# A change to a kernel

A Trainium2 kernel in raw Bass. Each change is traced through the code before it is run; then its result is given, and at the end why.

## The inputs

From the reference program:

~~~python
D_MODEL = 1024
BATCH = 1
SEQ = 256
DEPTH = 2
DEC_BATCH = 8
DEC_SEQ = 8
PAST_LEN = 2048
PAGE_SIZE = 128
N_A_LAYERS = DEPTH // 2
N_B_LAYERS = DEPTH - N_A_LAYERS
D_FF = 2816
CONV_W = 31
N_HEADS = 16
HEAD_DIM = D_MODEL // N_HEADS
N_KV = 4
GROUP = N_HEADS // N_KV
CMP_STRIDE = 16
L_CMP = 2 * CMP_STRIDE
CMP_HID = 128
SEL_BLK = 64
N_SELECT = 16
WINDOW = 512
W_BLK = 128
N_BAND = WINDOW // W_BLK + 1
SEL_QBLK = 16
N_KV_ROWS = 6
N_PAGED = 4
EPS = 1e-6
NEG = -1e30
FORCE = 1e9
F32 = jnp.float32
kernel_name = 'yoco_conformer_conv_nsa_step'
_drawn_inputs = setup_inputs
def setup_inputs(seed: int = 0) -> dict:
    key = jax.random.key(seed)
    ks = jax.random.split(key, 32)
    n_pages = PAST_LEN // PAGE_SIZE
    n_pool = (5 * DEC_BATCH * n_pages) // 4
    wbuf = min(WINDOW, PAST_LEN)
    def nrm(i, shape, scale=1.0):
        return jax.random.normal(ks[i], shape, F32) * scale
    page_table = jax.random.permutation(ks[3], n_pool)[:DEC_BATCH * n_pages]
    page_table = page_table.reshape(DEC_BATCH, n_pages).astype(jnp.int32)
    return {
        'x_prompt': nrm(0, (BATCH, SEQ, D_MODEL)),
        'x_sample': nrm(1, (DEC_BATCH, DEC_SEQ, D_MODEL)),
        'cache_kv': nrm(2, (n_pool, PAGE_SIZE, N_PAGED, N_KV, HEAD_DIM)),
        'page_table': page_table,
        'state_kv_win': nrm(4, (DEC_BATCH, wbuf, N_KV_ROWS - N_PAGED, N_KV, HEAD_DIM)),
        'state_conv': nrm(5, (N_A_LAYERS, DEC_BATCH, CONV_W - 1, D_MODEL), 0.5),
        'norm_g': 1.0 + nrm(6, (DEPTH, 3, D_MODEL), 0.02),
        'w_ff_in': nrm(7, (DEPTH, 2, D_MODEL, 2 * D_FF), D_MODEL ** -0.5),
        'w_ff_out': nrm(8, (DEPTH, 2, D_FF, D_MODEL), D_FF ** -0.5),
        'w_pw1': nrm(9, (N_A_LAYERS, D_MODEL, 2 * D_MODEL), D_MODEL ** -0.5),
        'w_dw': nrm(10, (N_A_LAYERS, CONV_W, D_MODEL), CONV_W ** -0.5),
        'b_dw': nrm(11, (N_A_LAYERS, D_MODEL), 0.01),
        'ln_g': 1.0 + nrm(12, (N_A_LAYERS, D_MODEL), 0.02),
        'ln_b': nrm(13, (N_A_LAYERS, D_MODEL), 0.01),
        'w_pw2': nrm(14, (N_A_LAYERS, D_MODEL, D_MODEL), D_MODEL ** -0.5),
        'g_kv': 1.0 + nrm(15, (D_MODEL,), 0.02),
        'w_kv': nrm(16, (D_MODEL, N_KV_ROWS * N_KV * HEAD_DIM), D_MODEL ** -0.5),
        'w_cmp1': nrm(17, (2, L_CMP, HEAD_DIM, CMP_HID), (L_CMP * HEAD_DIM) ** -0.5),
        'b_cmp1': nrm(18, (2, CMP_HID), 0.01),
        'w_cmp2': nrm(19, (2, CMP_HID, HEAD_DIM), CMP_HID ** -0.5),
        'b_cmp2': nrm(20, (2, HEAD_DIM), 0.01),
        'pe_cmp': nrm(21, (2, L_CMP, HEAD_DIM), 0.1),
        'w_qg': nrm(22, (N_B_LAYERS, D_MODEL, N_HEADS * HEAD_DIM + 3 * N_HEADS), D_MODEL ** -0.5),
        'w_o': nrm(23, (N_B_LAYERS, N_HEADS * HEAD_DIM, D_MODEL), (N_HEADS * HEAD_DIM) ** -0.5),
        'g_final': 1.0 + nrm(24, (D_MODEL,), 0.02),
    }
def setup_inputs(seed=0):
    import zlib
    import numpy as np
    out = dict(_drawn_inputs(seed))
    spreads = {}
    factors = {'b_dw': 4.247,
     'ln_g': 4.234,
     'ln_b': 8.0,
     'g_kv': 8.276,
     'b_cmp1': 59.328,
     'b_cmp2': 35.039,
     'g_final': 8.031,
     'pe_cmp': 6.192}
    for name, (base, spread) in spreads.items():
        noise = np.random.default_rng([zlib.crc32(name.encode()), seed]).standard_normal(out[name].shape)
        drawn = base * np.exp(spread * noise) if base else spread * noise
        out[name] = __import__('jax').numpy.asarray(drawn.astype(out[name].dtype))
    for name, factor in factors.items():
        out[name] = (out[name] * factor).astype(out[name].dtype)
    return out
~~~

## The kernel

This version passes the check below. Parts that the changes do not touch are left out, as marked.

~~~python
from contextlib import ExitStack
import numpy as np
import concourse.bass as bass
from concourse import mybir
from concourse.alu_op_type import AluOpType as ALU
ACT = mybir.ActivationFunctionType
F32 = mybir.dt.float32
F32R = mybir.dt.float32r
I32 = mybir.dt.int32
AX_X = mybir.AxisListType.X
P = 128
D = 1024
KT = D // P
SEQ = 256
NB = 8
NQ = 8
TS = NB * NQ
T = SEQ + TS
# ... lines 19 to 22 left out
NKV = 4
# ... lines 24 to 27 left out
NPAGE = 16
PAST = NPAGE * PAGE
NPOOL = 160
CS = 16
NCH = PAST // CS
NCP = SEQ // CS
# ... lines 34 to 47 left out
V_NORM, V_KV, V_FINAL, V_BDW, V_LNG, V_LNB = 0, 48, 56, 64, 72, 80
V_B1, V_B2, V_PE, V_ROWS = 88, 90, 91, 123
S_SEL, S_NEW, S_WIN, S_WNEW, S_CMP = 0, PAST, PAST + TS, PAST + TS + WIN, PAST + 2 * TS + WIN
S_COLS = S_CMP + P
CREDIT = 2
# ... lines 53 to 96 left out
class Phase:
# ... lines 98 to 101 left out
        self.end = self.base + n
    def upto(self, i, u, ahead=0):
        return i * 2 + (self.base + 2 * ahead + u + 1)
    def loaded(self, i, ahead=0):
# ... lines 106 to 116 left out
class Seen:
# ... lines 118 to 124 left out
    def wait(self, eng, sem, k=1):
        eng.wait_ge(sem, self.add(sem, k))
def program(nc, ins, outs, where):
    with ExitStack() as ctx:
        def sb(name, *shape, dt=F32):
            return ctx.enter_context(nc.sbuf_tensor(name, list(shape), dt))
        def both(name, n):
            with nc.sbuf_tensor(name + "_f32", [P, n], F32) as f:
                pass
            return f, sb(name + "_f32r", P, n, dt=F32R)
        def sem(name):
            return ctx.enter_context(nc.semaphore(name))
        const = sb("const", P, where["sel_bias"][0])
        xT = sb("xT", P, KT, T)
# ... lines 139 to 145 stand in the diff
        vcp = sb("vcp", NCP, 256)
        rows = sb("rows", P, 2, 6, 256)
        rowsS = sb("rowsS", TS, 6, 256)
        kT = sb("kT", P, 2, 2, T)
        w2 = sb("w2", P, 2, HD)
# ... lines 151 to 160 stand in the diff
        tmp = sb("tmp", P, 4, T)
        ptab = sb("ptab", P, NB, dt=I32)
        ptabf = sb("ptabf", P, NB)
        ptrow = sb("ptrow", 1, P, dt=I32)
        cidx = sb("cidx", P, NB * CS, dt=I32)
        cslot = sb("cslot", P, CS, dt=I32)
        gateP = sb("gateP", P, 2, 48)
        gateS = sb("gateS", P, 3, NB)
        gsig = sb("gsig", NH, 3 * TS)
# ... lines 170 to 173 left out
        PS = [PSA[:, i, :] for i in range(8)]
# ... lines 175 to 177 left out
        ident, meanm = cn("ident"), cn("mean")
# ... lines 179 to 181 left out
        def area(a, at, *shape):
            n = int(np.prod(shape))
            names = "abcd"[:len(shape)]
            return a[:, at:at + n].rearrange(f"p ({' '.join(names)}) -> p {' '.join(names)}",
                                             **dict(zip(names, shape))) if len(shape) > 1 else a[:, at:at + n]
# ... lines 187 to 203 left out
        sq = area(HF, 0, KT, T)
        xin = area(GF, 0, 3, D)
        full = area(GF, 0, KT, FULL_W)
        fullS = full[:, :, PROMPT_W:].rearrange("p k (b r) -> p k b r", b=NB)
        rowsf = rows[:, :, :, :].rearrange("p t c d -> p (t c d)")
        convS = rowsf[0:TS, 0:D]
        convP = rowsf[0:HIST, D:2 * D]
        hist = rowsf[0:120, 0:2 * D].rearrange("p (h d) -> p h d", h=2)
# ... lines 212 to 220 stand in the diff
        STGp = [area(GF, u * 4096, 8, 512) for u in range(2)]
        qT = area(GF, 8192, KT, T)
        w1p = area(GF, 8192 + KT * T, 2, 16, P)
        PT = area(GF, 8192 + KT * T, 23 * P)
        qbd = area(GF, 8192 + KT * T + 23 * P, 2, P)
        selb = area(HF, 0, PAST)
        KTb = area(SF, 0, 2, PAST)
        S = area(SF, 4096, S_COLS)
        KTw = area(SF, 4096 + S_COLS, 2, WIN)
        osb = tmp[:, 0, 0:256]
        ips = tmp[:, 1, 0:P]
        wst = [W[:, u, :].rearrange("p (r c) -> p r c", r=WR) for u in range(2)]
        oP = area(SF, 0, 2, 1024)
        SP_ = area(SF, 4104, 4, 528)
        PTp = area(SF, 4104 + 4 * 528, 2, 5, P)
# ... lines 236 to 242 stand in the diff
            gate_logits gate_sig gate_spread gate_out gate_mul dve_step
            qsl_ready p_scores p_biased p_max p_exp p_scaled p_turned p_PT p_out o_evac oP_turned oP_out
            win_stored attn_in
            kt_turned kt_out0 kt_out1 s_scores s_biased c_max c_exp c_scaled imp_sum imp_sumout imp_ready
            s_max s_exp s_scaled pt_turned pt_out o_ready o_copied o_turned o_out qbd_ready
            selb_loaded ptrow_loaded y_turned y_out pool_step""".split()
        m = {n: sem(n) for n in names}
        slab_loaded = [sem("slab_loaded0"), sem("slab_loaded1")]
        gathered = [sem("gathered0"), sem("gathered1")]
        half_used = [sem("half_used0"), sem("half_used1")]
        K_loaded, V_loaded, K_used, V_used = map(sem, ("K_loaded", "V_loaded", "K_used", "V_used"))
        win_loaded = [sem("win_loaded0"), sem("win_loaded1")]
        win_used = [sem("win_used0"), sem("win_used1")]
        SQ = 2 * KT
        OUTS_DOWN00 = FT + KT
# ... lines 258 to 263 stand in the diff
                with sp.Fori(0, ph.n // 2) as i:
                    for u in range(2):
                        sp.wait_ge(m["lo_ready"], ph.upto(i, u))
                        load(i, u)
            def ffn_up(layer, j):
                wi = ins["w_ff_in"][layer, j].rearrange("(k p) (h n) -> p k h n", p=P, h=2)
                def up(i, u):
                    for h in range(2):
                        sp.dma_start(Wgu[u][RAW][:, :, h, :], wi[:, :, h, bass.ds(i * 256 + u * P, P)]) \
# ... lines 273 to 284 left out
            sp.dma_start(const[:, first], ins["const"][:, first]).then_inc(m["consts_loaded"], 16)
            sp.dma_start(xin[:, 0:2, :], ins["x_prompt"][0].rearrange("(t p) d -> p t d", p=P)) \
              .then_inc(m["x_loaded"], 16)
            sp.dma_start(xin[0:TS, 2, :], ins["x_sample"].rearrange("b t d -> (b t) d")).then_inc(m["x_loaded"], 16)
            def vload(row, n, src):
                sp.dma_start(vr[row:row + n, 0:P], src).then_inc(m["vecs_loaded"], 16)
# ... lines 291 to 296 left out
            for h in range(2):
                sp.dma_start(vr[V_B2:V_B2 + 1, h * HD:h * HD + HD], ins["b_cmp2"][0:1, :]).then_inc(m["vecs_loaded"], 16)
            vload(V_PE, 32, ins["pe_cmp"].rearrange("c (j s) d -> (c j) (s d)", s=2))
            wd = ins["w_dw"][0].rearrange("w (k p) -> (w k) p", p=P)
            for h in range(2):
                sp.dma_start(vr[0:124, P * (h + 1):P * (h + 2)], wd[124 * h:124 * h + 124]) \
                  .then_inc(m["vecs_loaded"], 16)
            ffn_up(0, 0)
            sp.dma_start(const[:, rest], ins["const"][:, rest]).then_inc(m["consts_loaded"], 16)
            pt = ins["page_table"]
            with nc.allow_non_contiguous_dma(reason="a table of 128 numbers"):
                for r in range(PAGE // CS):
                    sp.dma_start(ptab[r:P:PAGE // CS, :], pt.rearrange("b k -> k b")).then_inc(m["ptrow_loaded"], 16)
            sp.dma_start(ptrow[:, :], pt.rearrange("(a b) k -> a (b k)", a=1)).then_inc(m["ptrow_loaded"], 16)
            for h in range(2):
                sp.dma_start(hist[:, h, :], ins["state_conv"][0].rearrange("(h b) r d -> h (b r) d", h=2)[h]) \
                  .then_inc(m["hist_loaded"], 16)
            for c in range(2):
                sp.dma_start(w2[:, c, :], ins["w_cmp2"][c]).then_inc(m["misc_loaded"], 16)
            for g in range(NKV):
                sp.dma_start(b2v[0:1, g * HD:g * HD + HD], ins["b_cmp2"][1:2, :]).then_inc(m["misc_loaded"], 16)
            sp.dma_start(wg[:, :, :], ins["w_qg"][0][:, D:].rearrange("(k p) n -> p k n", p=P)) \
              .then_inc(m["misc_loaded"], 16)
# ... lines 320 to 326 left out
            sp.wait_ge(m["lo_ready"], PH["pw1"].end + CREDIT)
            for c in range(2):
                sp.dma_start(w1[:, c, :, :], ins["w_cmp1"][c].rearrange("(j s) d h -> (s d) j h", s=2)) \
                  .then_inc(m["w1_loaded"], 16)
            sp.wait_ge(m["kv_out"], 2 * NB)
            def wide(src):
                def load(i, u):
                    sp.dma_start(W256[u][RAW], src[:, :, bass.ds(i * 512 + u * 256, 256)]).then_inc(slab_loaded[u], 16)
# ... lines 335 to 340 left out
            def queries(i, u):
                for h in range(2):
                    for g in range(2):
                        sp.dma_start(W256[u][RAW][:, :, h * P + g * HD:h * P + g * HD + HD],
                                     wq[:, :, bass.ds(i * 512 + (g * 256 + (2 * u + h) * HD), HD)]) \
                          .then_inc(slab_loaded[u], 16)
            slabs("q", queries)
            sp.wait_ge(m["kv_stored"], 16)
            sp.wait_ge(m["evac_done"], OUTS_DOWN10 + CREDIT)
            for u in range(2):
                src = outs[2][0].rearrange("(n s) c g d -> n s (c g d)", s=CS)[:, 8 * u:8 * u + 8, 0:512]
# ... lines 352 to 386 stand in the diff
                for q in range(2):
                    for g in range(2):
                        sp.dma_start(W256[u][RAW][g * HD:g * HD + HD, q * NZ:q * NZ + NZ, :],
                                     wo[q, g, :, :, bass.ds(i * 512 + u * 256, 256)]).then_inc(slab_loaded[u], 16)
# ... lines 391 to 393 left out
        def pool_program(pool):
# ... lines 395 to 398 left out
            pool.wait_ge(m["evac_done"], OUTS_DOWN00 + CREDIT)
            pairs = cache.rearrange("n t (h c) g d -> (n t h) (c g d)", h=2)
            with pool.Fori(0, NB) as b:
                for u in range(2):
# ... lines 403 to 406 left out
                    pool.sem_inc(m["passed"], 1)
                    for s in range(8):
                        pool.indirect_dma_start(
                            out=STG[u][:, s, :], out_offset=None, in_=pairs,
                            in_offset=bass.IndirectOffsetOnAxis(ap=cslot[:, 8 * u + s:8 * u + s + 1], axis=0)) \
                            .then_inc(gathered[u], 16)
# ... lines 413 to 417 left out
            pool.dma_start(outs[6][0, 0], convP).then_inc(m["conv_stored"], 16)
            for b in range(NB):
                pool.dma_start(outs[7][0, b, HIST - NQ:, :], convS[b * NQ:b * NQ + NQ, :]) \
                    .then_inc(m["conv_stored"], 16)
            pool.wait_ge(m["evac_done"], OUTS_KV + CREDIT)
            flat = [outs[2][0].rearrange("(t p) c g d -> p t (c g d)", p=P),
                    outs[4][0].rearrange("(t p) c g d -> p t (c g d)", p=P)]
            for o, (c, n), done in zip(flat, ((0, 4), (4, 2)), (m["kv_stored"], m["stored"])):
                pool.dma_start(o, rows[:, :, c:c + n, :].rearrange("p t c d -> p t (c d)")).then_inc(done, 16)
            pool.dma_start(outs[3].rearrange("b t c g d -> (b t) (c g d)"),
                           rowsS[:, 0:4, :].rearrange("p c d -> p (c d)")).then_inc(m["stored"], 16)
            for b in range(NB):
# ... lines 430 to 435 stand in the diff
            pool.wait_ge(m["kv_stored"], 16)
            pool.wait_ge(m["conv_stored"], 16 * (NB + 1))
            pool.wait_ge(m["stored"], 16 * (2 + 2 + NB + 2))
        def pe_program(pe):
            seen = Seen()
            outs_ = [0]
            for s, n in ((m["slab_used"], CREDIT), (K_used, 1), (V_used, 1), (win_used[0], 1), (win_used[1], 1)):
                pe.sem_inc(s, n)
            def product(out, w, x, start, stop):
                pe.matmul(out, w[0], x[0], start=start, stop=False)
                pe.matmul(out, w[0], x[1], start=False, stop=False)
                return pe.matmul(out, w[1], x[0], start=False, stop=stop)
            def slabs(name, work, own_outs=True, first=None):
                ph, o = PH[name], outs_[0]
                def pair_of_slabs(i, first=None):
                    for u in range(2):
                        pe.wait_ge(m["lo_ready"], ph.upto(i, u) + CREDIT)
                        if own_outs:
                            pe.wait_ge(m["evac_done"], i * 2 + (o + u + 1))
                        work(i, u, first if u == 0 else None).then_inc(m["slab_used"], 1)
# ... lines 456 to 475 left out
            def down(name):
                ph, o = PH[name], outs_[0]
                def tile(i, u, gate_rows=None):
                    pe.wait_ge(m["evac_done"], i * 2 + (o + u + 1))
                    for h in range(2):
                        pe.wait_ge(m["lo_ready"], i * 4 + (ph.base + 2 * u + h + 1 + CREDIT))
                        if gate_rows and h:
                            pe.wait_ge(m["evac_done"], gate_rows)
# ... lines 484 to 487 left out
                        mm.then_inc(m["slab_used"], 1)
# ... lines 489 to 503 left out
            def channel_mean(ready):
                seen.wait(pe, *ready)
                pe.matmul(PS[4][:, 0:T], meanm, stat[:, 0, :], start=True, stop=True).then_inc(m["mean_ready"], 1)
            def rows_in():
                n = seen.add(m["h_ready"], KT) - KT
                return lambda k: pe.wait_ge(m["h_ready"], n + k + 1)
            def ffn(name, steps):
                if steps:
# ... lines 512 to 537 stand in the diff
                for g in range(2):
                    mm = pe.matmul(PS[0][g * HD:g * HD + HD, 0:2 * n], w2[:, 0, :], h4[:, g, :, :], start=True, stop=True)
                mm.then_inc(m["kv_ready"], 1)
                pe.wait_ge(m["gelu_ready"], b * 2 + 2)
                for g in range(NKV):
                    pe.matmul(PS[1][0:n, g * HD:g * HD + HD], ones[0:1, 0:n], b2v[0:1, g * HD:g * HD + HD],
                              start=True, stop=False)
                    mm = pe.matmul(PS[1][0:n, g * HD:g * HD + HD], hgel[:, 1, g * n:g * n + n], w2[:, 1, :],
                                   start=False, stop=True)
                mm.then_inc(m["kv_ready"], 1)
            pe.wait_ge(m["consts_loaded"], 16)
            pe.wait_ge(m["x_loaded"], 32)
# ... lines 550 to 553 left out
            pe.wait_ge(m["vecs_loaded"], 16 * 12)
            pe.wait_ge(m["turned_out"], 1)
            pe.transpose(PS[0][:, 0:V_ROWS], vr[0:V_ROWS, 0:P], ident[0:V_ROWS, 0:V_ROWS]).then_inc(m["turned"], 1)
# ... lines 557 to 562 left out
            pe.wait_ge(m["hist_loaded"], 32)
            pe.wait_ge(m["consts_loaded"], 32)
            for h in range(2):
                for a in range(2):
                    for k in range(4):
                        kk = 4 * a + k
                        mm = pe.transpose(PS[4 + 2 * h + a][:, k * 120:k * 120 + 120],
                                          hist[:, h, kk * P:kk * P + P], ident[0:120, 0:120])
                    mm.then_inc(m["turned"], 1)
            pe.wait_ge(m["hist_out"], 1)
            channel_mean((m["x_step"], SQ))
            slabs("pw1", gated, first=rows_in())
            pe.wait_ge(m["vnew_ready"], 1)
            for k in range(KT):
                b, c = k // 4, (k % 4) * P
                pe.transpose(PS[b][0:TS, c:c + P], vnew[:, k, :], ident)
# ... lines 579 to 593 stand in the diff
            ffn("01", SQ)
            channel_mean((m["x_step"], SQ))
            slabs("kv", kv, first=rows_in())
            pe.wait_ge(m["evac_done"], outs_[0] + CREDIT)
            for br in range(2):
                for q in range(2):
                    for t, (at, n) in enumerate(TOK_TILES):
                        src = rows[:, t, 2 + 2 * br, q * P:q * P + P] if t < 2 else rowsS[:, 2 + 2 * br, q * P:q * P + P]
                        mm = pe.transpose(PS[4 + 2 * br + q][:, at:at + n], src, ident[0:n, 0:n])
# ... lines 603 to 612 left out
            for r in range(3):
                for k in range(KT):
                    mm = product(PS[6][0:NH, r * TS:r * TS + TS], [w[:, k, r * NH:r * NH + NH] for w in (wgh, wgl)],
                                 [x[:, k, SEQ:] for x in hR], k == 0, k == KT - 1)
            mm.then_inc(m["gate_logits"], 1)
            pe.wait_ge(m["gate_sig"], 2)
            pe.matmul(PS[7][:, 0:3 * TS], cn("head_rows", NH), gsig[:, :], start=True, stop=True) \
# ... lines 620 to 627 stand in the diff
                    return z * 4 + (16 * q + w + 1 - 4 * back)
                def scores(z, w):
                    g, t = w // 2, w % 2
                    n = P * (t + 1)
# ... lines 632 to 641 left out
                def turn(z, back, w):
                    t = w % 2
                    pe.wait_ge(m["p_scaled"], unit(z, back, w))
                    if q or w or not isinstance(z, int) or z - back:
                        pe.wait_ge(m["p_PT"], unit(z, back, w) - 1)
                    for c in range(2 * (t + 1)):
                        br, k = c // (t + 1), c % (t + 1)
                        pe.transpose(PS[4][:, c * P:c * P + P], SP_[:, w, br * 256 + k * P:br * 256 + k * P + P], ident)
                    pe.transpose(PS[5][0:NCP, 0:P], SP_[:, w, 512:528], ident).then_inc(m["p_turned"], 1)
# ... lines 651 to 688 left out
            def turn_probs(b, g):
# ... lines 690 to 692 left out
                pe.sem_inc(m["passed"], 1)
# ... lines 694 to 696 left out
            def batch_scores(i, off, before):
# ... lines 698 to 706 left out
                def turn_keys(r, tiles):
                    pe.wait_ge((m["kt_out0"], m["kt_out1"])[r % 2], b * 5 + (r // 2 + 1))
                    for c, t in enumerate(tiles):
                        mm = pe.transpose(PS[r % 2][:, c * P:c * P + P], t, ident)
                        if r == 8 and c == 0:
                            mm.then_inc(K_used, 1)
# ... lines 713 to 727 left out
                pe.wait_ge(win_loaded[u], i * 16 + (off // 2 * 16 + 16))
# ... lines 729 to 742 left out
            def batch_values(i, off):
# ... lines 744 to 746 left out
                pe.wait_ge(V_loaded, b * 256 + 256)
                pe.wait_ge(m["o_copied"], b + 1)
                pe.wait_ge(m["pt_out"], b * 6 + (6 + CREDIT))
# ... lines 750 to 759 left out
                pe.transpose(PS[4][:, 256:384], osb[:, 0:P], ident).then_inc(V_used, 1)
                pe.transpose(PS[4][:, 384:512], osb[:, P:256], ident).then_inc(m["o_turned"], 1)
# ... lines 762 to 783 left out
        def act_program(act):
            seen = Seen()
            def split(ph, i, u, ahead=0):
                act.wait_ge(slab_loaded[u], ph.loaded(i, ahead))
                act.wait_ge(m["slab_used"], ph.upto(i, u, ahead))
                act.activation(flat_slab[u][HI][:, 0:ph.cols], flat_slab[u][RAW][:, 0:ph.cols], ACT.Copy) \
                    .then_inc(m["hi_ready"], 1)
# ... lines 791 to 803 left out
            def glu(name, after, half, func):
                def work(i, u):
                    act.wait_ge(m["slab_used"], PH[name].upto(i, u) + CREDIT)
                    act.activation(tmp[:, u, :], PS[2 * u + half][:, 0:T], func).then_inc(m["act_glu"], 1)
                slabs(name, after, work)
            def root():
                act.activation(warm[:, :], eps[:, :], ACT.Sqrt)
                seen.wait(act, m["mean_ready"])
                act.activation(stat[:, 1, :], PS[4][:, 0:T], ACT.Sqrt, bias=eps[:, 0:1]).then_inc(m["std_ready"], 1)
            def rows_hi():
                for k in range(KT):
                    seen.wait(act, m["h_raw"])
                    act.activation(hR[0][:, k, :], tmp[:, k % 4, :], ACT.Copy).then_inc(m["h_hi"], 1)
            def ffn(name, after):
# ... lines 818 to 824 stand in the diff
                        loaded(t // 8)
                    src = halves[j // 4][0:n, 2 * (j % 4):2 * (j % 4) + 2, c * 256:c * 256 + 256]
# ... lines 827 to 844 stand in the diff
                                   bias=cst[:, c:c + 1]).then_inc(m["gelu_ready"], 1)
                act.wait_ge(m["kv_ready"], b * 2 + 1)
                act.activation(kout, PS[0][:, 0:2 * n].rearrange("p (q n) -> p q n", q=2), ACT.Identity,
                               bias=vecs[:, V_B2:V_B2 + 1]).then_inc(m["kv_out"], 1)
                act.wait_ge(m["kv_ready"], b * 2 + 2)
                act.activation(vout, PS[1][0:n, 0:256], ACT.Copy).then_inc(m["kv_out"], 1)
            act.sem_inc(m["rt_ready"], CREDIT)
            for u in range(2):
                act.sem_inc(half_used[u], CREDIT_H)
            for k in range(KT):
                act.wait_ge(m["turned"], k + 1)
                act.activation(xT[:, k, :], PS[k][:, 0:T], ACT.Copy).then_inc(m["turned_out"], 1)
            for i, (dst, n) in enumerate(((vecs[:, :], V_ROWS), (wdw[:, 0:124], 124), (wdw[:, 124:248], 124))):
                act.wait_ge(m["turned"], KT + 1 + i)
                act.activation(dst, PS[i][:, 0:n], ACT.Copy).then_inc(m["turned_out"], 1)
# ... lines 860 to 879 left out
            for h in range(2):
                act.activation(convS[:, 512 * h:512 * h + 512], PS[h][0:TS, :], ACT.Copy).then_inc(m["conv_rows"], 1)
                act.activation(convP[:, 512 * h:512 * h + 512], PS[2 + h][0:HIST, :], ACT.Copy) \
# ... lines 883 to 897 stand in the diff
            for u in range(2):
                split(PH["pw2"], 0, u)
            root()
            seen.wait(act, m["cen_ready"])
            def silu(k):
                act.activation(csum[:, k, :], csum[:, k, :], ACT.Silu, scale=vecs[:, V_LNG + k:V_LNG + k + 1],
                               bias=vecs[:, V_LNB + k:V_LNB + k + 1]).then_inc(m["h_raw"], 1)
            silu(0)
            for k in range(KT):
                if k < KT - 1:
                    silu(k + 1)
                seen.wait(act, m["h_raw"])
                act.activation(hR[0][:, k, :], csum[:, k, :], ACT.Copy).then_inc(m["h_hi"], 1)
# ... lines 911 to 916 left out
            for i in range(4):
                act.wait_ge(m["kT_turned"], i + 1)
                act.activation(kT[:, i // 2, i % 2, :], PS[4 + i][:, 0:T], ACT.Copy).then_inc(m["kT_out"], 1)
# ... lines 920 to 922 left out
            slabs("q", None)
            act.wait_ge(m["gate_logits"], 1)
            act.activation(gateP[:, :, :], PS[5][:, 0:96].rearrange("p (t n) -> p t n", t=2), ACT.Sigmoid) \
# ... lines 926 to 932 stand in the diff
                    act.wait_ge(m["p_max"], z * 4 + (16 * q + w + 1))
                    for r in range(3):
                        x = SP_[:, w, 512:528] if r == 0 else SP_[:, w, 256 * (r - 1):256 * (r - 1) + n]
                        e = act.activation(x, x, ACT.Exp, bias=small[:, w, r:r + 1],
                                           accum_out=small[:, w, 4 + r:5 + r] if r else None)
                    e.then_inc(m["p_exp"], 1)
                def probs(z, back, w):
# ... lines 940 to 943 left out
                    act.activation(PTp[0:NCP, v, 4, :], PS[5][0:NCP, 0:P], ACT.Copy).then_inc(m["p_PT"], 1)
# ... lines 945 to 954 left out
            for s, n in ((m["kt_out0"], 1), (m["pt_out"], CREDIT), (m["o_copied"], 1)):
                act.sem_inc(s, n)
            def probs_out(b, g):
                act.wait_ge(m["pt_turned"], b * 6 + (g + 1))
                if g == 0:
                    act.activation(PT[0:TS, 0:256], PS[5][0:TS, 0:256], ACT.Copy)
                    act.activation(PT[:, 256:384], PS[5][:, 256:384], ACT.Copy).then_inc(m["pt_out"], 1)
                else:
                    at = (3 + 4 * (g - 1)) * P
                    act.activation(PT[:, at:at + 512], PS[5 + g % 2][:, :], ACT.Copy).then_inc(m["pt_out"], 1)
            def batch_scores(b, last):
                def keys(r):
                    act.wait_ge(m["kt_turned"], b * 10 + (r + 1))
                    dst = KTb[:, r // 4, (r % 4) * 512:(r % 4) * 512 + 512] if r < 8 else KTw[:, r - 8, :]
                    act.activation(dst, PS[r % 2][:, :], ACT.Copy).then_inc(m["kt_out0"], 1)
# ... lines 970 to 983 left out
                act.activation(ips, PS[4][:, 0:P], ACT.Copy).then_inc(m["imp_sumout"], 1)
# ... lines 985 to 990 left out
            def batch_out(b):
                act.wait_ge(m["o_ready"], b + 1)
                act.activation(osb, PS[7][:, 0:256], ACT.Copy).then_inc(m["o_copied"], 1)
# ... lines 994 to 1002 left out
            for k in range(KT):
                act.activation(hR[0][:, k, :], oT[:, k, :], ACT.Copy).then_inc(m["h_hi"], 1)
# ... lines 1005 to 1010 left out
        def dve_program(dve):
# ... lines 1012 to 1018 left out
            def low(u, upto, cols):
                dve.wait_ge(m["hi_ready"], upto)
                raw, hi, lo = [x[:, 0:cols] for x in flat_slab[u]]
                dve.tensor_tensor(lo, raw, hi, ALU.subtract).then_inc(m["lo_ready"], 1)
# ... lines 1023 to 1038 left out
                dve.tensor_tensor(tmp[:, 2 + slot, :], x, x, ALU.mult).then_inc(m["x_step"], 1)
                dve.wait_ge(m["x_step"], step + 1)
                dve.tensor_tensor(stat[:, 0, :], stat[:, 0, :], tmp[:, 2 + slot, :], ALU.add).then_inc(m["x_step"], 1)
            def down(name, after):
                ph, o, x0 = PH[name], outs_[0], x_steps[0]
                def tile(i, u, last=False):
# ... lines 1045 to 1052 left out
                    dve.scalar_tensor_tensor(x, PS[2 * u][:, 0:T], 0.5, x, ALU.mult, ALU.add).then_inc(m["evac_done"], 1)
                    dve.wait_ge(m["evac_done"], i * 2 + (o + u + 1 + CREDIT))
# ... lines 1055 to 1065 left out
            def gate_rows(name):
                g0, a0 = gates_[0], glus[0]
                def work(i, u):
                    t, hi, lo = tmp[:, 2 + u, :], *[x[:, bass.ds(i * 2 + u, 1), :].rearrange("p a t -> p (a t)") for x in gR]
                    dve.wait_ge(m["act_glu"], i * 2 + (a0 + u + 1))
                    dve.tensor_tensor(t, PS[2 * u + 1][:, 0:T], tmp[:, u, :], ALU.mult).then_inc(m["gate_step"], 1)
                    dve.wait_ge(m["gate_step"], i * 4 + (g0 + 2 * u + 1))
                    dve.tensor_copy(hi, t).then_inc(m["gate_step"], 1)
                    dve.wait_ge(m["gate_step"], i * 4 + (g0 + 2 * u + 2))
                    dve.tensor_tensor(lo, t, hi, ALU.subtract).then_inc(m["evac_done"], 1)
# ... lines 1076 to 1078 left out
            def residual_pair(name, after):
                o, x0 = outs_[0], x_steps[0]
                def work(i, u):
                    x = xT[:, bass.ds(i * 4 + 2 * u, 2), :]
                    dve.tensor_tensor(x, PSA[:, 2 * u:2 * u + 2, 0:T], x, ALU.add).then_inc(m["evac_done"], 1)
                    dve.wait_ge(m["evac_done"], i * 2 + (o + u + 1 + CREDIT))
# ... lines 1085 to 1094 left out
            def rows_lo(k, src):
                seen.wait(dve, m["h_hi"])
                dve.tensor_tensor(hR[1][:, k, :], src, hR[0][:, k, :], ALU.subtract).then_inc(m["h_ready"], 1)
            def norm(g):
                for k in range(KT + 1):
                    if k < KT:
                        dve.scalar_tensor_tensor(tmp[:, k % 4, :], xT[:, k, :], vecs[:, g + k:g + k + 1], stat[:, 2, :],
                                                 ALU.mult, ALU.mult).then_inc(m["h_raw"], 1)
# ... lines 1103 to 1111 left out
            for s, n in ((m["evac_done"], CREDIT), (m["lo_ready"], CREDIT)):
                dve.sem_inc(s, n)
# ... lines 1114 to 1129 left out
            dve.wait_ge(m["ptrow_loaded"], 16 * 9)
            dve.wait_ge(m["consts_loaded"], 16)
# ... lines 1132 to 1136 left out
            def conv_rows_in(i, u):
                dve.wait_ge(m["act_glu"], i * 2 + (glus[0] + u + 1))
                k = bass.ds(i * 2 + u, 1)
                dve.tensor_tensor(full[:, k, HIST:PROMPT_W].rearrange("p a t -> p (a t)"),
                                  PS[2 * u][:, 0:SEQ], tmp[:, u, 0:SEQ], ALU.mult)
                dve.tensor_tensor(fullS[:, k, :, HIST:].rearrange("p a b r -> p (a b) r"),
                                  PS[2 * u][:, SEQ:T].rearrange("p (b r) -> p b r", b=NB),
                                  tmp[:, u, SEQ:].rearrange("p (b r) -> p b r", b=NB), ALU.mult) \
# ... lines 1145 to 1155 stand in the diff
                        lambda tap: fullS[:, k, :, bass.ds(tap, NQ)])
            for k in range(KT):
                o1, i1, o2, i2 = conv_tiles(k)
                for o, x in ((o1, i1(0)), (o2, i2(0))):
                    dve.tensor_scalar(o, x, wdw[:, k:k + 1], vecs[:, V_BDW + k:V_BDW + k + 1], ALU.mult, ALU.add) \
                        .then_inc(m["conv_step"], 1)
            with dve.Fori(0, TAPS - 1) as j:
# ... lines 1163 to 1174 left out
            dve.tensor_tensor(csum[:, :, :], csum[:, :, :], mu, ALU.subtract).then_inc(m["cen_ready"], 1)
# ... lines 1176 to 1183 left out
            dve.wait_ge(m["wg_hi"], 1)
# ... lines 1185 to 1191 left out
            dve.wait_ge(m["conv_stored"], 16 * (NB + 1))
# ... lines 1193 to 1195 left out
            def kv_rows(i, u):
# ... lines 1197 to 1199 left out
                dve.tensor_copy(rowsS[:, c, :].rearrange("p a n -> p (a n)"), PS[2 * u + 1][0:TS, 0:256]) \
                    .then_inc(m["evac_done"], 1)
            slabs("kv", "up10", kv_rows)
            ffn("10", V_NORM + 24, "q")
            root()
            norm(V_NORM + 32)
            def queries(i, u):
# ... lines 1207 to 1215 stand in the diff
            settle()
            dve.tensor_reduce(gateS[:, :, :], gm, AX_X, ALU.add).then_inc(m["gate_out"], 1)
            did(dve.memset(qsl[:, :, :], 0.0))
            settle()
            PSTEPS = 20
            pbase = steps[1]
            def queries_of(z, ahead):
                for g in range(2):
                    s = dve.tensor_copy(qsl[g * HD:g * HD + HD, g, :],
                                        qT[g * HD:g * HD + HD, bass.ds(z + ahead, 1), 0:SEQ].rearrange("p a t -> p (a t)"))
# ... lines 1226 to 1293 left out
            dve.sem_inc(m["s_biased"], CREDIT)
            dve.sem_inc(m["kt_out1"], 1)
# ... lines 1296 to 1300 left out
            def batch_scores(b):
# ... lines 1302 to 1339 left out
                def chunk(c):
                    dve.wait_ge(m["s_scores"], b * 6 + (c + 1))
                    at = 512 * (c - 1)
                    dst, bias = (S[:, at:at + 512], selb[:, at:at + 512]) if c < 5 else \
# ... lines 1344 to 1349 left out
                dve.sem_inc(m["passed"], 1)
                did(dve.max(out=top8[:, 0, :], in_=imp[:, 0, :]))
                settle()
                dve.sem_inc(m["passed"], 1)
# ... lines 1354 to 1356 left out
                dve.sem_inc(m["passed"], 1)
                did(dve.max(out=top8[:, 1, :], in_=imp[:, 1, :]))
                settle()
                dve.sem_inc(m["passed"], 1)
# ... lines 1361 to 1440 left out
def kernel(**inputs):
# ... lines 1442 to 1450 left out
    outs = [nc.dram_tensor(f"out_{name}", list(shape), F32, kind="ExternalOutput").ap() for shape, name in _OUTS]
# ... lines 1452 to 1454 left out
~~~

## The check

Each version is built for the chip and then run in the instruction-level simulator with its race detector on. The run must end, and the outputs must be finite and agree with the reference within bounds. A version can fail by a data race, a semaphore race, a deadlock, NaN or inf, wrong values, a read of memory that it has not written, or a refusal by the build. The simulator fills memory that was never written with NaN and refuses most reads of bytes that still belong to an earlier tile.

## Change 1, to the kernel above

~~~diff
--- before.py
+++ after.py
@@ -139,7 +139,7 @@
         W = sb("W", P, 2, 2 * D)
         SF, SR = both("S", 8 * D)
         HF, HR = both("H", 2 * KT * T)
-        GF, GR = both("G", 14848)
+        GF, GR = both("G", 14968)
         kcT = sb("kcT", P, NB, 2, P)
         vc = sb("vc", P, NB, 256)
         kcTp = sb("kcTp", P, 2, NCP)
@@ -151,10 +151,12 @@
         b2v = sb("b2v", 1, 256)
         ones = sb("ones", 1, P)
         wg = sb("wg", P, KT, 48)
+        neg_ident = sb("neg_ident", P, P, dt=F32R)
+        pes = sb("pes", P, 32, 2, dt=F32R)
         wgh, wgl = sb("wgh", P, KT, 48, dt=F32R), sb("wgl", P, KT, 48, dt=F32R)
         vecs = sb("vecs", P, V_ROWS)
         wdw = sb("wdw", P, TAPS * KT)
-        cst = sb("cst", P, 2)
+        cst, cst_part = sb("cst", P, 2), sb("cst_part", P, 2)
         eps = sb("eps", P, 1)
         warm = sb("warm", P, 1)
         stat = sb("stat", P, 3, T)
@@ -212,9 +214,11 @@
         vr = rowsf[:, 2 * D:2 * D + 3 * P]
         STG = [area(GF, 4720 + u * 4096, 8, 512) for u in range(2)]
         w1 = W[:, :, :].rearrange("p c (j h) -> p c j h", h=P)
-        RT = area(SF, 0, 2, 2, 514)
-        hgel = area(SF, 2056, 2, 512)
-        RL = area(SF, 3080, 2, 512)
+        w1s = [area(SR, part * 4096, 2, 16, P) for part in range(2)]
+        RTs = area(HR, 0, 2, 2, 514), area(GR, 12912, 2, 2, 514)
+        RTp = area(HR, 0, 2, 2, 66), area(HR, KT * T, 2, 2, 66)
+        hgel = area(W[:, 1, :], 0, 2, 512)
+        RL = area(W[:, 1, :], 1024, 2, 512)
         vnew = stat[:, :, :].rearrange("p a t -> p (a t)")[:, 0:KT * TS].rearrange("p (k t) -> p k t", k=KT)
         pages = [area(GF, u * 4096, NPAGE, 256) for u in range(2)]
         kpg, vpg = pages
@@ -236,7 +240,7 @@
         qsl = area(SF, 4104 + 4 * 528 + 1280, 2, 256)
         yout = area(SF, 0, 3, D)
         PH = slab_phases()
-        names = """hi_ready lo_ready x_step gate_step h_raw h_hi w1_loaded w1p_loaded wg_hi cst_ready passed kv_stored conv_stored consts_loaded vecs_loaded x_loaded misc_loaded hist_loaded slab_used evac_done act_glu
+        names = """hi_ready lo_ready x_step gate_step h_raw h_hi w1_loaded w1p_loaded w1_high w1_low rt_high rt_low wg_hi cst_ready passed kv_stored conv_stored consts_loaded vecs_loaded x_loaded misc_loaded hist_loaded slab_used evac_done act_glu
             turned turned_out sq_ready ssum_ready mean_ready std_ready rstd_ready h_ready setup_done
             conv_step conv_init hist_out cen_ready idx_ready slot_ready rt_turned rt_ready rl_ready vnew_ready z_ready gelu_ready
             kv_ready kv_out conv_turned conv_rows stored kT_turned kT_out prow_loaded q_ready
@@ -258,6 +262,13 @@
         OUTS_KV = 2 * (FT + KT) + KT + 4 + 6
         OUTS_DOWN10 = OUTS_KV + FT + KT
         cache = ins["cache_kv"]
+        def load_pages(eng, b, c, page, used, loaded):
+            eng.wait_ge(used, b + 1)
+            eng.sem_inc(m["passed"], 1)
+            for k in range(NPAGE):
+                n = eng.value_load(ptrow[0:1, bass.ds(b * NPAGE + k, 1)], min_val=0, max_val=NPOOL - 1)
+                src = cache[bass.ds(n, 1), :, c, :, :].rearrange("a t g d -> t (a g d)")
+                eng.dma_start(page[:, k, :], src).then_inc(loaded, 16)
         def sp_program(sp):
             def slabs(name, load):
                 ph = PH[name]
@@ -352,35 +363,23 @@
                 sp.dma_start(STGp[u][0:NCP], src).then_inc(m["prow_loaded"], 16)
                 sp.dma_start(w1p[:, u, :, :], ins["w_cmp1"][u].rearrange("(j s) d h -> (s d) j h", s=2)) \
                   .then_inc(m["w1p_loaded"], 16)
+            sp.wait_ge(m["lo_ready"], PH["q"].end + CREDIT)
+            sp.wait_ge(m["kv_out"], 2 * (NB + 1))
             sp.wait_ge(m["gate_logits"], 2)
             sp.dma_start(selb, ins["const"][:, const.shape[1]:]).then_inc(m["selb_loaded"], 16)
-            sp.wait_ge(m["lo_ready"], PH["q"].end + CREDIT)
-            sp.wait_ge(m["kv_out"], 2 * (NB + 1))
             sp.wait_ge(m["ptrow_loaded"], 16 * 9)
-            def load_pages(b, c, page, used, loaded):
-                sp.wait_ge(used, b + 1)
-                sp.sem_inc(m["passed"], 1)
-                for k in range(NPAGE):
-                    n = sp.value_load(ptrow[0:1, bass.ds(b * NPAGE + k, 1)], min_val=0, max_val=NPOOL - 1)
-                    src = cache[bass.ds(n, 1), :, c, :, :].rearrange("a t g d -> t (a g d)")
-                    sp.dma_start(page[:, k, :], src).then_inc(loaded, 16)
             def load_keys(i, off):
                 b, u = i * 2 + off, off % 2
-                load_pages(b, 2, kpg, K_used, K_loaded)
+                load_pages(sp, b, 2, kpg, K_used, K_loaded)
                 sp.wait_ge(win_used[u], i + (off // 2 + 1))
                 sp.sem_inc(m["passed"], 1)
                 sp.dma_start(W[:, u, :], ins["state_kv_win"].rearrange("b (p r) c g d -> b p (r c g d)", r=WR)
                              [bass.ds(b, 1)].rearrange("a p c -> p (a c)")).then_inc(win_loaded[u], 16)
-            def load_values(i, off):
-                load_pages(i * 2 + off, 3, vpg, V_used, V_loaded)
             load_keys(0, 0)
             with sp.Fori(0, NB // 2 - 1) as i:
                 for u in range(2):
                     load_keys(i, u + 1)
-                    load_values(i, u)
             load_keys(NB // 2 - 1, 1)
-            for u in range(2):
-                load_values(NB // 2 - 1, u)
             sp.wait_ge(m["o_out"], 2 * NB)
             wo = ins["w_o"][0].rearrange("(q g z d) n -> q g d z n", q=2, g=2, z=NZ)
             def out_proj(i, u):
@@ -430,6 +429,10 @@
                 pool.dma_start(outs[5].rearrange("b t c g d -> b t (c g d)")[b, WIN - NQ:, :],
                                rowsS[b * NQ:b * NQ + NQ, 4:6, :].rearrange("p c d -> p (c d)")) \
                     .then_inc(m["stored"], 16)
+            pool.wait_ge(m["ptrow_loaded"], 16 * 9)
+            pool.wait_ge(m["kv_out"], 2 * (NB + 1))
+            with pool.Fori(0, NB) as b:
+                load_pages(pool, b, 3, vpg, V_used, V_loaded)
             pool.wait_ge(m["y_out"], 6)
             pool.dma_start(outs[0][0].rearrange("(t p) d -> p t d", p=P), yout[:, 0:2, :]).then_inc(m["stored"], 16)
             pool.dma_start(outs[1].rearrange("b t d -> (b t) d"), yout[0:TS, 2, :]).then_inc(m["stored"], 16)
@@ -512,26 +515,37 @@
                     channel_mean((m["x_step"], steps))
                 slabs("up" + name, gated, first=rows_in())
                 down("down" + name)
-            def compress(n, b, w1):
+            def compress(n, b, RT):
+                def turn(t):
+                    c = t % 2
+                    pe.wait_ge(m["rt_ready"], b * 16 + (t + 1))
+                    pe.wait_ge(m["rl_ready"], b * 16 + (t + 1))
+                    for g in range(NKV):
+                        tr = pe.matmul(PS[5 + c][:, g * n:g * n + n], RL[0:n, c, g * P:g * P + P], ident[0:n, 0:n],
+                                       start=g == 0, stop=g == 3, is_transpose=True)
+                    tr.then_inc(m["rt_turned"], 1)
+                def low_part(t):
+                    j, c = t // 2, t % 2
+                    pe.wait_ge(m["rt_high"], b * 16 + (t + 1))
+                    pe.matmul(PS[5 + c][:, 0:4 * n], neg_ident[:, :], RT[0][:, j % 2, c, 0:4 * n], start=False, stop=True,
+                              skip_group_check=True).then_inc(m["rt_low"], 1)
                 def first_layer(t):
                     j, c = t // 2, t % 2
                     pe.wait_ge(m["rt_ready"], b * 16 + (t + 1 + CREDIT))
-                    z = PS[(7, 4)[c]]
-                    pe.matmul(z[:, 0:4 * n], w1[:, c, j, :], RT[:, j % 2, c, 0:4 * n], start=j == 0, stop=False)
-                    mm = pe.matmul(z[:, 0:4 * n], w1[:, c, 8 + j, :], RT[:, j % 2, c, 1:4 * n + 1],
-                                   start=False, stop=j == 7)
+                    z = PS[(7, 4)[c]][:, 0:4 * n]
+                    for h in range(2):
+                        mm = product(z, [w[:, c, 8 * h + j, :] for w in w1s], [x[:, j % 2, c, h:4 * n + h] for x in RT],
+                                     t < 2 and h == 0, j == 7 and h == 1)
                     if t >= 14:
                         mm.then_inc(m["z_ready"], 1)
                 for t in range(16):
-                    j, c = t // 2, t % 2
-                    pe.wait_ge(m["rt_ready"], b * 16 + (t + 1))
-                    pe.wait_ge(m["rl_ready"], b * 16 + (t + 1))
-                    for g in range(NKV):
-                        tr = pe.transpose(PS[5 + c][:, g * n:g * n + n], RL[0:n, c, g * P:g * P + P],
-                                          ident[0:n, 0:n])
-                    tr.then_inc(m["rt_turned"], 1)
+                    turn(t)
                     if t:
-                        first_layer(t - 1)
+                        low_part(t - 1)
+                    if t > 1:
+                        first_layer(t - 2)
+                low_part(15)
+                first_layer(14)
                 first_layer(15)
                 pe.wait_ge(m["gelu_ready"], b * 2 + 1)
                 h4 = hgel[:, 0, 0:4 * n].rearrange("p (q g n) -> p g q n", q=2, g=2)
@@ -579,15 +593,16 @@
                 mm = pe.transpose(PS[2 + b][0:HIST, c:c + P], full[:, k, PROMPT_W - HIST:PROMPT_W], ident)
             mm.then_inc(m["conv_turned"], 1)
             pe.wait_ge(m["conv_rows"], 4)
-            pe.wait_ge(m["w1_loaded"], 32)
+            pe.wait_ge(m["w1_low"], 1)
             pe.wait_ge(m["misc_loaded"], 16 * 7)
             for c in range(2):
                 for j in range(16):
-                    mm = pe.matmul(PS[3][:, 256 + c:257 + c], w1[:, c, j, :],
-                                   vecs[:, V_PE + 16 * c + j:V_PE + 16 * c + j + 1], start=j == 0, stop=j == 15)
+                    for part in range(2):
+                        mm = pe.matmul(PS[3][:, 2 * c:2 * c + 2], w1s[part][:, c, j, :], pes[:, 16 * c + j, :],
+                                       start=j == 0 and part == 0, stop=j == 15 and part == 1)
             mm.then_inc(m["turned"], 1)
             with pe.Fori(0, NB) as b:
-                compress(P, b, w1)
+                compress(P, b, RTs)
             channel_mean((m["ssum_ready"], 1))
             channel_mean((m["ssum_ready"], 1))
             slabs("pw2", pair, first=rows_in())
@@ -620,8 +635,8 @@
                 .then_inc(m["gate_spread"], 1)
             pe.wait_ge(m["evac_done"], outs_[0] + CREDIT)
             pe.wait_ge(m["gate_out"], 1)
-            pe.wait_ge(m["w1p_loaded"], 32)
-            compress(NCP, NB, w1p)
+            pe.wait_ge(m["w1_low"], 2)
+            compress(NCP, NB, RTp)
             pe.wait_ge(m["kv_out"], 2 * (NB + 1))
             for q in range(2):
                 def unit(z, back, w):
@@ -818,7 +833,7 @@
                 rows_hi()
                 glu("up" + name, "down" + name, 0, ACT.Silu)
                 slabs("down" + name, after)
-            def compress(n, b, kout, vout, loaded, halves):
+            def compress(n, b, kout, vout, loaded, halves, RT):
                 def relay(t):
                     j, c = t // 2, t % 2
                     if t % 8 == 0:
@@ -827,18 +842,26 @@
                     s = act.activation(RL[0:n, c, :].rearrange("p (g s d) -> p s g d", g=NKV, s=2),
                                        src.rearrange("p s (g d) -> p s g d", g=NKV), ACT.Copy)
                     s.then_inc(m["rl_ready"], 1)
+                def low_part(t):
+                    j, c = t // 2, t % 2
+                    act.wait_ge(m["rt_low"], b * 16 + (t + 1))
+                    act.activation(RT[1][:, j % 2, c, 0:4 * n], PS[5 + c][:, 0:4 * n], ACT.Copy) \
+                        .then_inc(m["rt_ready"], 1)
                 relay(0)
                 relay(1)
                 for t in range(16):
                     j, c = t // 2, t % 2
                     act.wait_ge(m["rt_turned"], b * 16 + (t + 1))
-                    act.activation(RT[:, j % 2, c, 0:4 * n], PS[5 + c][:, 0:4 * n], ACT.Copy) \
-                        .then_inc(m["rt_ready"], 1)
+                    act.activation(RT[0][:, j % 2, c, 0:4 * n], PS[5 + c][:, 0:4 * n], ACT.Copy) \
+                        .then_inc(m["rt_high"], 1)
+                    if t:
+                        low_part(t - 1)
                     if t < 14:
                         relay(t + 2)
                     if t in (6, 14):
                         act.wait_ge(m["rl_ready"], b * 16 + (8 + 8 * (t // 14)))
                         act.sem_inc(half_used[t // 14], 1)
+                low_part(15)
                 for c in range(2):
                     act.wait_ge(m["z_ready"], b * 2 + (c + 1))
                     act.activation(hgel[:, c, 0:4 * n], PS[(7, 4)[c]][:, 0:4 * n], ACT.Gelu_apprx_tanh,
@@ -883,15 +906,24 @@
                     .then_inc(m["conv_rows"], 1)
             act.wait_ge(m["misc_loaded"], 16 * 7)
             act.activation(wgh[:, :, :], wg[:, :, :], ACT.Copy).then_inc(m["wg_hi"], 1)
+            act.wait_ge(m["w1_loaded"], 32)
+            for c in range(2):
+                act.activation(w1s[0][:, c, :, :], w1[:, c, :, :], ACT.Copy).then_inc(m["w1_high"], 1)
+            act.activation(pes[:, :, 0], vecs[:, V_PE:V_PE + 32], ACT.Copy)
+            act.activation(neg_ident[:, :], ident, ACT.Copy, scale=-1.0).then_inc(m["w1_high"], 1)
             act.wait_ge(m["turned"], KT + 8)
             for c in range(2):
-                act.activation(cst[:, c:c + 1], PS[3][:, 256 + c:257 + c], ACT.Identity,
+                act.activation(cst_part[:, c:c + 1], PS[3][:, 2 * c:2 * c + 1], ACT.Identity,
                                bias=vecs[:, V_B1 + c:V_B1 + c + 1]).then_inc(m["cst_ready"], 1)
-            act.wait_ge(m["cst_ready"], 2)
+                act.wait_ge(m["cst_ready"], 2 * c + 1)
+                act.activation(cst[:, c:c + 1], PS[3][:, 2 * c + 1:2 * c + 2], ACT.Identity,
+                               bias=cst_part[:, c:c + 1]) \
+                    .then_inc(m["cst_ready"], 1)
+            act.wait_ge(m["cst_ready"], 4)
             with act.Fori(0, NB) as b:
                 compress(P, b, kcT[:, bass.ds(b, 1), :, :].rearrange("p a q n -> p (a q) n"),
                          vc[:, bass.ds(b, 1), :].rearrange("p a n -> p (a n)"),
-                         lambda u: act.wait_ge(gathered[u], b * 128 + 128), STG)
+                         lambda u: act.wait_ge(gathered[u], b * 128 + 128), STG, RTs)
             seen.wait(act, m["mean_ready"])
             seen.wait(act, m["cen_ready"])
             act.activation(sq[:, :, :], csum[:, :, :], ACT.Square).then_inc(m["sq_ready"], 1)
@@ -926,7 +958,9 @@
                 .then_inc(m["gate_sig"], 1)
             act.wait_ge(m["gate_logits"], 2)
             act.activation(gsig[:, :], PS[6][0:NH, 0:3 * TS], ACT.Sigmoid).then_inc(m["gate_sig"], 1)
-            compress(NCP, NB, kcTp[:, :, :], vcp[:, :], lambda u: act.wait_ge(m["prow_loaded"], 32), STGp)
+            act.wait_ge(m["w1p_loaded"], 32)
+            act.activation(w1s[0][:, :, :, :], w1p[:, :, :, :], ACT.Copy).then_inc(m["w1_high"], 1)
+            compress(NCP, NB, kcTp[:, :, :], vcp[:, :], lambda u: act.wait_ge(m["prow_loaded"], 32), STGp, RTp)
             for q in range(2):
                 def exps(z, w):
                     n = P * (w % 2 + 1)
@@ -1145,11 +1179,17 @@
                     .then_inc(m["evac_done"], 1)
             slabs("pw1", None, conv_rows_in)
             glus[0] += KT
-            dve.memset(RT[:, :, :, 4 * P:4 * P + 2], 0.0)
+            for x in RTs:
+                dve.memset(x[:, :, :, 4 * P:4 * P + 2].bitcast(F32), 0.0)
             dve.wait_ge(m["evac_done"], outs_[0] + CREDIT)
             dve.wait_ge(m["hist_out"], 4)
             dve.tensor_copy(vnew.rearrange("p k (b r) -> p k b r", b=NB), fullS[:, :, :, HIST:]) \
                 .then_inc(m["vnew_ready"], 1)
+            for c in range(2):
+                dve.wait_ge(m["w1_high"], c + 1)
+                dve.tensor_tensor(w1s[1][:, c, :, :], w1[:, c, :, :], w1s[0][:, c, :, :], ALU.subtract)
+            dve.wait_ge(m["w1_high"], 3)
+            dve.tensor_tensor(pes[:, :, 1], vecs[:, V_PE:V_PE + 32], pes[:, :, 0], ALU.subtract).then_inc(m["w1_low"], 1)
             def conv_tiles(k):
                 return (csum[:, k, 0:SEQ], lambda tap: full[:, k, bass.ds(tap, SEQ)],
                         csum[:, k, SEQ:].rearrange("p (b r) -> p b r", b=NB),
@@ -1207,9 +1247,12 @@
                 dve.tensor_scalar(qT[:, bass.ds(i * 4 + 2 * u, 2), :], PSA[:, 2 * u:2 * u + 2, 0:T], QSCALE, None,
                                   ALU.mult).then_inc(m["evac_done"], 1)
             slabs("q", None, queries)
-            dve.memset(RT[:, :, :, 4 * NCP:4 * NCP + 2], 0.0)
             dve.wait_ge(m["evac_done"], outs_[0] + CREDIT)
             dve.wait_ge(m["gate_spread"], 1)
+            for x in RTp:
+                dve.memset(x[:, :, :, 4 * NCP:4 * NCP + 2].bitcast(F32), 0.0)
+            dve.wait_ge(m["w1_high"], 4)
+            dve.tensor_tensor(w1s[1][:, :, :, :], w1p[:, :, :, :], w1s[0][:, :, :, :], ALU.subtract).then_inc(m["w1_low"], 1)
             gm = tmp[:, 1, 0:3 * TS].rearrange("p (n q) -> p n q", q=NQ)
             own = cn("own_query").rearrange("p (a q) -> p a q", a=1).broadcast_to([P, 3 * NB, NQ])
             did(dve.tensor_tensor(gm, PS[7][:, 0:3 * TS].rearrange("p (n q) -> p n q", q=NQ), own, ALU.mult))
~~~

### Trace

1. Hunks in order.
- G grows from 14848 to 14968 columns.
- `neg_ident` (128), `pes` (64) and `cst_part` (2) are new.
- `RT` (SF) becomes `RTs` (HR 0:2056 and GR 12912:14968) and `RTp` (HR 0:264 and HR 2560:2824). `w1s` takes SR 0:8192. `hgel` and `RL` move to `W[:,1,:]`.
- Semaphores `w1_high w1_low rt_high rt_low` are new.
- `load_pages` is shared. Value pages move from the SP queue to the Pool queue, and the `selb` load moves behind `kv_out`.
- PE `compress` gets `turn`, `low_part` and a three-product `first_layer` (banks 4 to 7). The pe constant goes to bank 3, columns 0:4.
- ACT gets `low_part`, high copies and a two-part `cst`. DVE gets low parts and new memsets.

2. Areas. STG ends at 4720+8192=12912, and `RTs[1]` needs 2·2·514=2056, ending at 14968: exact. `RTs[0]` ends at 2056 in H. Could it meet `csum`, which DVE accumulates meanwhile? The definition of `csum` is left out. However, `sq` (HF 0:2560) is written from `csum`, `split(PH["pw2"],0,u)` fills S while `csum` lives, and STG and `full` fill G to 12912. HF 2560:5120 or a tensor of its own remains, and neither meets 0:2056. `w1s` is 2·4096=8192, all of S. Growth is 314 columns, 1256 bytes per partition; the width of `const` is left out, so no total can be formed.

3. First write of `w1s[0]`. Might PE still read pw1 slabs in SR? ACT writes it after the conv row copies, whose data come from PE's transposes following `slabs("pw1", ...)`, marked by `conv_turned`; the line waiting on it is left out. Independently, ACT's pw1 `glu` waits `slab_used` for every slab. PE matmuls complete in program order, so SR is free.

4. DVE memset of `RTs` on hR bytes, directly after the pw1 loop. `conv_rows_in` waits `act_glu`, and that follows `slab_used` of the last slab, so PE has finished with HR. gR in GR belonged to the finished ffn 00. PE learns of the zeros through `vnew_ready`, incremented by a later DVE instruction. Reads `h:4n+h` reach column 512, which is zeroed.

5. `w1_high` and `w1_low`. ACT gives 1 and 2 (halves), then 3 with `neg_ident`, after the `pes` high column on the same FIFO engine. DVE waits 1, 2, 3 and gives `w1_low` 1. PE waits that, then runs the bank 3 matmuls. Deadlock? DVE needs ACT, which needs `w1_loaded` (SP needs `lo_ready` of pw1, already given) and `conv_rows` after `vnew_ready`, which DVE issues before its new waits. No cycle.

6. Does `RL` or `hgel` overwrite raw w1 half 1 early? The first `relay` follows ACT's `act.wait_ge(m["turned"], KT + 8)`, incremented by PE after `w1_low`, after DVE read w1. Ordered.

7. Bank 3. PE waits `conv_rows` 4, so ACT is done with it. c=0 fills columns 0:2 and c=1 columns 2:4. The start for c=1 clears bits and not data (the Trainium skill, PSUM page), and c=0 is complete. Column 0 holds w·pe_hi and column 1 w·pe_lo; ACT adds both and the bias. `cst_ready` runs 1, 2, 3, 4 with waits 1, 3, 4.

8. Transposed groups. `start=g == 0` clears the bank once; g=1..3 overwrite clear bits. Does the later `neg_ident` matmul with `start=False` add? The PSUM page says an fp32 transpose sets its bits and a matmul without first_mm adds where set. With four starts only g=3 would stay set, but here all four do. The bank then holds x−hi.

9. Loop, b=0. t=0: `turn(0)` needs `rt_ready` 1 (credit 2). ACT writes hi(0), `rt_high`=1. t=1: `turn(1)` needs 2; PE `low_part(0)` waits `rt_high` 1, `rt_low`=1; ACT after hi(1) writes lo(0), `rt_ready`=3. t=2: `turn(2)` needs 3, so lo(0) has been read before bank 5 is rewritten; `first_layer(0)` also needs 3. t=8: `turn(8)` needs 9, meaning lo(6), given in ACT trip 7 after `turn(7)` and PE `low_part(6)`. End: PE `low_part(15)` waits `rt_high` 16; `first_layer(14)` needs 17, `first_layer(15)` needs 18, given by ACT's final `low_part(15)`. Each count rises 16 per batch. No deadlock.

10. Slot reuse. RT slot (j%2,c) recurs after four t. ACT writes hi(t+4) after `rt_turned` of `turn(t+4)`; PE issued `first_layer(t)` before that, so it is complete. `relay(t+2)` follows `rt_turned` t+1, so its RL slot is free. At the batch edge, all `first_layer` calls precede the next `turn(0)`. z banks 7 and 4 restart after `gelu_ready`.

11. Arithmetic. `t < 2 and h == 0` starts each z bank once; the stop falls at j=7, h=1. hi·hi, hi·lo and lo·hi replace the fp32 product, dropping only lo·lo. All its operands are F32R, with widths 512 or 64, and 2 for `pes`. The `.bitcast(F32)` memsets put exact zeros into F32R bytes; the Trainium skill does not say whether a build check objects.

12. Release after batch 7. SP loads pw2 into W after `kv_out` 16, behind every RL and hgel read. ACT splits into SR after its own compress, with z already consumed. `sq` over `RTs[0]` likewise.

13. Second compress. DVE memsets `RTp` after `gate_spread`, which PE issues after the gate logits that read hR. ACT copies w1p into SR after `gate_logits` 2 and `w1p_loaded`; q's SR reads precede if PE's q slabs precede the gates, whose line is left out, though `evac_done` at `outs_[0] + CREDIT` after them fits. DVE waits `w1_high` 4 and gives `w1_low` 2 before `gate_out`; PE waits both. No cycle. `RTp[1]`, at HR 2560, meets hR[1].

14. `selb` lands on HF 0:2048, over `RTp[0]`, so its old place would race; now `kv_out` 18 comes first. Does compress need selb or anything SP issues afterwards? w1p and STGp are issued earlier, so no hang.

15. Value pages on Pool. ptrow is ready at 16·9, and STGp (GF 0:8192) is released by `kv_out` 18. Trips b=0..7 wait `V_used` b+1 with PE's credit of 1 and add 256 each; PE waits b·256+256. Only Pool increments `V_loaded`, and the next batch cannot start before the last is consumed. Pages may now arrive during prompt attention; the printed areas there are SF and qT at 8192, none in GF 4096:8192. SP's key loop keeps eight calls. Earlier Pool stores precede these waits, so `conv_stored` is not held up.

16. No fault was found. Riskiest is the accumulation of −hi onto transposed data in banks 5 and 6, closed by `start=g == 0` with the `rt_high` and `rt_ready` waits. Residual doubts are total space and a build rule for F32R producers. The forecast is a pass.

Verdict before the run: it passes the check (chance of passing: 77 in 100).

### Result

The version failed with a data race.

~~~text
RaceCondition: Single-core race (core 0)
READ(S_f32r) without proper synchronization with prior op WRITE(S_f32) which is DVE instruction #1115, but this READ is only synchronized with DVE instructions through #1114.
Prior Instruction I-4653 : DVE Memset out=[dt.float32@S_f32_set+7496:[[8192, 128], [1, 512]]] mode=Const constant=0  update:S[dve_step]++1
Current Instruction I-9177 :  PE Matmult out=[dt.float32@PSA_set+2048:[[4096, 128], [1, 64]]] in=[dt.float32r@H_f32r_set+67:[[5120, 128], [1, 64]], dt.float32r@S_f32r_set+7424:[[8192, 128], [1, 128]]] start_tensor_calc=False stop_tensor_calc=False tile_size=(128, 128) tile_position=(0, 0) 
~~~

## Trying a fix

The prior write is the DVE memset of `qsl`, S columns 4104+2112+1280 = 7496 up to 8008. The current read is PE's matmul on S columns 7424 to 7551, written as F32R. 7424 is 4096+26·128, so it is `w1s[1]`, c=1, j=10. The moving operand at H+67 and the output at PSA+2048 (bank 4) fit `first_layer(5)`, h=1, of the prompt `compress`. PE waits `gate_out`, the DVE instruction just before the memset, and nothing orders the memset itself. It can zero parts of j=10 to 14.

The change put `w1s` over all of S; before it, `RT`, `hgel` and `RL` ended at 4104. The first `queries_of` copies into `qsl` have the same slip. DVE must wait for the last `first_layer` before the memset; `z_ready` at 2·(NB+1) marks that, and covers both. S has no free columns for moving `qsl`.

~~~diff
--- before.py
+++ after.py
@@ -1259,4 +1259,5 @@
             settle()
             dve.tensor_reduce(gateS[:, :, :], gm, AX_X, ALU.add).then_inc(m["gate_out"], 1)
+            dve.wait_ge(m["z_ready"], 2 * (NB + 1))
             did(dve.memset(qsl[:, :, :], 0.0))
             settle()
~~~

`z_ready` rises by two in each of nine compressions, so 18 is its final count, and PE gives it after every read of `w1s`. DVE has already given `w1_low` 2 and `gate_out`, and the printed PE and ACT compression waits need nothing later from DVE, so no cycle appears. No space is added. The remaining risk is a fault that this one hid, in the prompt attention or the value pages on Pool. A pass is likely. Chance of passing: 79 in 100.

The patched version passed the check.

The run, not repeated on a chip, confirms that a wait on the last first-layer matmul orders the `qsl` memset after the reads of `w1s`; the `queries_of` copies follow it on the same engine. The calls of `queries_of`, and any waits before them, are in lines left out, so the printed code does not show that these copies had the same slip. The patch cures the fault and keeps the change whole. DVE gives up overlapping the memset and its later work with the first layer of the prompt `compress`. Giving `qsl` 512 columns of its own would keep the overlap, but takes space.

## Why change 1 failed

A write must be ordered after the last read of the data it replaces, as well as after the earlier writes of those bytes; message and code show it. Before the change the prompt weights were read from `w1p` in G, so clearing `qsl` early touched nothing in use.

On a chip the result could be wrong too: the Trainium skill's overview calls unsynchronised access by independent engines a real hazard, and zeros could replace weights still to be read.

The trace in hindsight. Step 13 went wrong. It rested on "DVE waits `w1_high` 4 and gives `w1_low` 2 before `gate_out`; PE waits both", checking that the weights were written before the read but not that they survived until it. The DVE line after `gate_out`, printed in the code, clears `qsl`.

Step 2 had already said "`w1s` is 2·4096=8192, all of S", yet did not compare that extent with every other SF area. The start of `qsl` would have shown the overlap, and the missing wait before its memset the race.

Step 15 inspected the prompt attention areas only against the value pages, not against `w1s`. Step 16 therefore named the wrong riskiest access, the transposed accumulation in banks 5 and 6. The 314 columns of step 2 and the `rt_ready` counts of step 9 hold.

To carry over. When a change moves a buffer into a shared area, list every alias of that area by column range, and for each writer that overlaps check that it is ordered after the last read of the data it replaces as well as after the earlier writes, whether by a wait of its own or by a chain of waits.
